# A change to a kernel

A Trainium2 kernel in Tile. Each change is traced through the code before it is run; then its result is given, and at the end why.

## The inputs

From the reference program:

~~~python
D_MODEL = 1024
BATCH = 1
SEQ = 512
DEPTH = 1
CHUNK = 64
MIX_WIDTH = D_MODEL
POOL_WIDTH = D_MODEL // 2
POOL_GROUPS = 4
POOL_GROUP_DIM = POOL_WIDTH // POOL_GROUPS
POOL_WINDOWS = (2, 4, 8, 16)
GDN_WIDTH = MIX_WIDTH - POOL_WIDTH
GDN_HEADS = 4
GDN_HEAD_DIM = GDN_WIDTH // GDN_HEADS
CONV_WIDTH = 4
D_FF = 4 * D_MODEL
EPS = 1e-6
IN_WIDTH = POOL_WIDTH + 4 * GDN_WIDTH + 2 * GDN_HEADS
DEPTH_2 = 2
N_MIXERS = 2
NEG_INF = -1e30
FORCE_SCORE = 1e9
N_HEADS = 16
HEAD_DIM = 64
N_KV_GROUPS = 4
HEADS_PER_GROUP = N_HEADS // N_KV_GROUPS
ATTN_WIDTH = N_HEADS * HEAD_DIM
KV_WIDTH = N_KV_GROUPS * HEAD_DIM
CMP_BLOCK = 32
CMP_STRIDE = 16
CMP_HIDDEN = 256
SEL_BLOCK = 64
SEL_TOPK = 16
WINDOW = 512
Q_BLOCK = 64
NSA_IN = ATTN_WIDTH + 6 * KV_WIDTH + 3 * N_HEADS + ATTN_WIDTH
SSM_WIDTH = D_MODEL
SSM_GROUP = 16
SSM_GROUPS = SSM_WIDTH // SSM_GROUP
SSM_STATE = 64
SCAN_CHUNK = 128
DT_MIN = 1e-3
DT_MAX = 1e-1
_drawn_inputs = setup_inputs
def setup_inputs(seed=0):
    out = dict(first_inputs(seed))
    for name, value in second_inputs(seed + 1).items():
        if name != "x":
            out[name + "_2"] = value
    return out
def setup_inputs(seed=0):
    import zlib
    import numpy as np
    out = dict(_drawn_inputs(seed))
    spreads = {}
    factors = {'norm_mix': 3.092,
     'gdn_norm': 7.112,
     'norm_mlp': 3.416,
     'l0_norm_2': 7.109,
     'l0_cmp_k_pe_2': 8.0,
     'l0_cmp_v_pe_2': 34.094,
     'l1_norm_2': 27.38,
     'l1_log_dt_2': 83.176,
     'l1_lambda_re_2': 200.0,
     'l1_lambda_im_2': 70.744,
     'l1_b_re_2': 139.92,
     'l1_b_im_2': 133.24,
     'l1_c_re_2': 130.688,
     'l1_c_im_2': 111.784,
     'final_norm_2': 23.804}
    for name, (base, spread) in spreads.items():
        noise = np.random.default_rng([zlib.crc32(name.encode()), seed]).standard_normal(out[name].shape)
        drawn = base * np.exp(spread * noise) if base else spread * noise
        out[name] = __import__('jax').numpy.asarray(drawn.astype(out[name].dtype))
    for name, factor in factors.items():
        out[name] = (out[name] * factor).astype(out[name].dtype)
    return out
~~~

## The kernel

This version passes the check below. Parts that the changes do not touch are left out, as marked.

~~~python
import math
from contextlib import ExitStack
import numpy as np
import concourse.bass as bass
import concourse.tile as tile
from concourse import mybir
F32 = mybir.dt.float32
F32R = mybir.dt.float32r
I32 = mybir.dt.int32
AF = mybir.ActivationFunctionType
ALU = mybir.AluOpType
AX = mybir.AxisListType
PSUM = bass.MemoryType.PSUM
EPS = 1e-6
MANUAL = {mybir.EngineType.SP, mybir.EngineType.PE}
ORDERED = MANUAL | {mybir.EngineType.DVE, mybir.EngineType.Activation, mybir.EngineType.Pool}
RUSH = 200
LATER = 4000
POOLED = (2, 3, 4, 5)
LATE = 1.1
SHARE = 0.5
BLOCKED = object()
def weave(tc, main, sides):
    t, owed, active = 0.0, 0.0, []
    while sides or active:
        for e in list(sides):
            if e[0]():
                sides.remove(e)
                active.append([t, e[1]])
        due = min(active, key=lambda e: e[0]) if active else None
        if due is None or due[0] > t or owed > 0.0:
            owed -= 0.22
            if next(main, BLOCKED) is BLOCKED:
                assert due is not None or any(e[0]() for e in sides)
                t, owed = max(t, due[0] if due else t), 0.0
            else:
                t += 0.22
            continue
        with tc.high_priority(RUSH):
            step = next(due[1], None)
        if step is None:
            active.remove(due)
        else:
            t += step[0]
            owed = max(owed, -0.22) + SHARE * step[0]
            due[0] = t + LATE * step[1]
    while next(main) is not BLOCKED:
        pass
class Job:
    def __init__(self, src, width, products=None, ready=None, cut=None, store=None, whole=False):
        self.src, self.width, self.products, self.ready, self.cut, self.store, self.whole = src, width, products, ready, cut, store, whole
class Kit:
    def __init__(self, tc, ctx, ident):
        self.tc, self.nc, self.ctx = tc, tc.nc, ctx
        self.consts = ctx.enter_context(tc.tile_pool(name="consts", bufs=1))
        ctx.enter_context(tc.tile_pool(name="pad", bufs=1, side="right")).tile([128, 8], F32, name="pad")
        self.wraw = ctx.enter_context(tc.tile_pool(name="wraw", bufs=2))
        self.whl = ctx.enter_context(tc.tile_pool(name="whl", bufs=2))
        self.state = ctx.enter_context(tc.tile_pool(name="state", bufs=1))
        self.work = ctx.enter_context(tc.tile_pool(name="work", bufs=2))
        self.psd = ctx.enter_context(tc.tile_pool(name="psd", bufs=3, space=PSUM))
        nc = self.nc
        self.ones = self.consts.tile([128, 128], F32, name="ones")
        nc.vector.memset(self.ones, 1.0)
        self.identr = self.consts.tile([128, 128], F32R, name="ident")
        nc.gpsimd.dma_start(self.identr, ident)
        self.ident = self.identr.bitcast(F32)
        self.hbuf = self.state.tile([128, 8, 512], F32, name="hbuf")
        self.xhbuf = self.state.tile([128, 8, 512], F32R, name="xhbuf")
        self.xlbuf = self.state.tile([128, 8, 512], F32R, name="xlbuf")
        self.h = [self.hbuf[:, k, :] for k in range(8)]
        self.xhi = [self.xhbuf[:, k, :] for k in range(8)]
        self.xlo = [self.xlbuf[:, k, :] for k in range(8)]
        self.xs = list(zip(self.xhi, self.xlo))
        self.ahead = 3
        self.jobs, self.later, self.raws, self.halves = [], [], {}, {}
        self.passes = self.steps()
    def load(self, src, width):
        raw = self.wraw.tile([128, width], F32, tag="raw", name="raw")
        dst = raw if len(src.shape) == 2 else raw.rearrange("p (m c) -> p m c", m=src.shape[1])
        self.nc.sync.dma_start(dst, src)
        return raw
    def halve(self, hi, lo, raw, a):
        s = slice(a, min(a + 512, raw.shape[1]))
        self.nc.scalar.copy(hi[:, s], raw[:, s])
        self.nc.vector.tensor_tensor(lo[:, s], raw[:, s], hi[:, s].bitcast(F32), ALU.subtract)
    def room(self, width, pool=None, tag=""):
        return [(pool or self.whl).tile([128, width], F32R, tag=n + tag, name=n, bufs=1 if pool else 2) for n in ("hi", "lo")]
    def weights(self, width, raw, *place):
        hi, lo = self.room(width, *place)
        with ExitStack() as order:
            for ins in self.behind:
                order.enter_context(self.tc.issue_after(ins.ins))
            for a in range(0, width, 512):
                self.halve(hi, lo, raw, a)
        return hi, lo
    behind = ()
    def dense_steps(self, halves, xs, done):
        hi, lo = halves
        kt = len(xs)
        ps = self.psd.tile([128, 512], F32, tag="ps", name="ps")
        mm = self.nc.tensor.matmul
        for k in range(kt):
            s = slice(k * 128, (k + 1) * 128)
            for n, (w, x) in enumerate(((hi, 0), (hi, 1), (lo, 0))):
                mm(ps, w[:, s], xs[k][x], start=k == 0 and n == 0, stop=k == kt - 1 and n == 2)
                if k == kt - 1 and n == 2:
                    done(ps)
                yield
    def queue(self, src, products=None, ready=None, width=1024, **kw):
        self.jobs.append(Job(src, width, products, ready, **kw))
        return self.jobs[-1]
    def fetch(self, t):
        if t < len(self.jobs) and t not in self.raws:
            self.raws[t] = self.load(self.jobs[t].src, self.jobs[t].width) if self.jobs[t].src is not None else None
    def cut(self, t):
        if t < len(self.jobs) and t not in self.halves:
            job = self.jobs[t]
            self.halves[t] = self.weights(job.width, self.raws[t], *(job.store() if job.store else ())) if job.src is not None else (None, None)
    def steps(self):
        raws, halves = self.raws, self.halves
        t = 0
        while True:
            if t == len(self.jobs):
                while self.later:
                    self.later.pop(0)()
                yield BLOCKED
                continue
            for ahead in range(self.ahead):
                self.fetch(t + ahead)
                if ahead < 2:
                    self.cut(t + ahead)
            while self.later:
                self.later.pop(0)()
            job = self.jobs[t]
            while job.products is None or job.ready and not job.ready():
                yield BLOCKED
            if job.cut:
                count, last = job.cut
# ... lines 140 to 175 left out
    def after(self, f, *args):
        self.later.append(lambda: f(*args))
# ... lines 178 to 300 left out
def mlp(K, wup, wdown, wcol, first, then, beside):
    nc, tc = K.nc, K.tc
    R, held = {}, []
    with tc.tile_pool(name="hid", bufs=2) as hp, tc.tile_pool(name="mt", bufs=2) as tp, \
            tc.tile_pool(name="mps", bufs=2, space=PSUM) as mps, tc.manual_schedule(engines=MANUAL):
# ... lines 306 to 336 left out
        K.norm_bank = lambda: mps.tile([128, 512], F32, tag="mps", name="nps")
        K.lead(K.norm_steps(wcol, R), R, held)
        K.norm_bank = None
# ... lines 340 to 387 left out
def gdn_chain(K, h, inputs, cst, G, gw, bank, result, mid):
# ... lines 389 to 566 left out
    S = None
    for i in range(4):
# ... lines 569 to 577 left out
        S = S2
# ... lines 579 to 600 left out
def block1(K, vec, wcol, W, V, mx, mixh, mixl, then):
# ... lines 602 to 604 left out
    with tc.tile_pool(name="gq", bufs=1) as gq, tc.tile_pool(name="gw", bufs=2) as gw, \
            tc.tile_pool(name="gps", bufs=5, space=PSUM) as gps:
# ... lines 607 to 824 left out
def nsa(K, norms, W, cst, first, then):
# ... lines 826 to 833 left out
    with ExitStack() as pools:
        def pool(name, bufs, **kw):
            return pools.enter_context(tc.tile_pool(name=name, bufs=bufs, reuse_waits="tile", **kw))
        nr, nq, nw = pool("nr", 1, side="right"), pool("nq", 1), pool("nw", 2)
# ... lines 838 to 863 left out
        def source(c, gp):
            def done(ps):
                t = scaled(ps, "src")
                for g2 in range(2):
                    K.after(move, KD[c][0:64, gp * 2 + g2, 0:512], t[halves[g2], :], p)
                    K.after(move, KD[c][64:128, gp * 2 + g2, 0:511], t[halves[g2], 1:512], p)
# ... lines 870 to 872 left out
        def key(b, gp):
            def done(ps):
# ... lines 875 to 879 left out
                for g2 in range(2):
                    for h in halves:
                        K.after(move, K1[b][h, gp * 2 + g2, cols], hi[halves[g2], :])
                        K.after(move, KL[b][h, gp * 2 + g2, cols], lo[halves[g2], :])
                K.after(seen.add, (b, gp))
            return xs, done
        def query(gp, r):
            def done(ps):
# ... lines 888 to 892 left out
                for g2 in range(2):
                    K.after(move, QS[gp][halves[g2], g2, :, r, :], hi[halves[g2], :].rearrange("p (i t) -> p i t", i=4))
                    K.after(move, QS[gp][halves[1 - g2], g2, :, r, :], lo[halves[g2], :].rearrange("p (i t) -> p i t", i=4))
                K.after(seen.add, ("q", gp, r))
# ... lines 897 to 902 left out
        def gate(gp, r):
            def done(ps):
# ... lines 905 to 909 left out
                if gp:
                    K.after(move, szd[r], z)
                    K.after(seen.add, ("zd", r))
                    K.after(fetch_gates)
# ... lines 914 to 940 left out
        def four(c, q):
            for jt in range(q * 4, q * 4 + 4):
                K.after(blocks, c, jt)
# ... lines 944 to 1228 left out
def kept(t):
    S = {n: t[:, a:b] for n, (a, b) in KEPT.items()}
# ... lines 1231 to 1238 left out
def s5_params(K, P, W, sc, keep):
    nc = K.nc
    S = kept(keep)
# ... lines 1242 to 1363 left out
class Prepared:
    def __init__(self, K, sd):
        self.K = K
# ... lines 1367 to 1369 left out
    def steps(self, W, consts):
        K = self.K
        nc, tc = K.nc, K.tc
        with ExitStack() as stack:
            def pool(name, bufs, **kw):
                return stack.enter_context(tc.tile_pool(name=name, bufs=bufs, reuse_waits="tile", **kw))
            yield NORM
            keep_p = pool("spk", 1, side="right")
# ... lines 1378 to 1383 left out
            P = temps.enter_context(tc.tile_pool(name="spt", bufs=1, side="right"))
# ... lines 1385 to 1399 left out
            self.sw = pool("spw", 1, side="right")
# ... lines 1401 to 1419 left out
    def matrices(self, b):
        sw, p = self.sw, self.K.nc.gpsimd
        bb, rc = self.bb[:, b * 13:b * 13 + 12], self.rc[:, b * 12:b * 12 + 12]
        F = sw.tile([128, 8, 8, 16], F32, name="F")
        F2 = sw.tile([128, 8, 9, 16], F32, tag="F2", name="F2")
# ... lines 1425 to 1428 left out
        V = sw.tile([128, 8, 9, 16], F32, name="V", bufs=2)
        V2 = sw.tile([128, 8, 9, 16], F32, tag="F2", name="V2")
# ... lines 1431 to 1435 left out
    def turn(self, F):
        nc = self.K.nc
        Wt = self.sw.tile([128, 2, 4, 128], F32, name="Wt")
# ... lines 1439 to 1444 left out
    def lags(self, b, V):
# ... lines 1446 to 1453 left out
        kd = self.sw.tile([128, 2, 128], F32, name="kd")
# ... lines 1455 to 1458 left out
    def phases(self, b):
        nc, S, sw = self.K.nc, self.S, self.sw
        v = nc.vector
        f0, f1, rd = (sw.tile([128, 4, 64], F32, name=n) for n in ("f0", "f1", "rd"))
        def bc(t, n):
            return t[:, b * 8:b * 8 + 4, None].to_broadcast([128, 4, n])
        io = self.sc[:, None, 0:64].to_broadcast([128, 4, 64])
        v.tensor_tensor(f0, io, bc(S["phh"], 64), ALU.mult)
        v.tensor_tensor(f1, io, bc(S["phl"], 64), ALU.mult)
        v.tensor_tensor(rd, f0, f1, ALU.add)
        v.tensor_scalar(rd, rd, MAGIC, MAGIC, ALU.add, ALU.subtract)
        v.tensor_tensor(f0, f0, rd, ALU.subtract)
        v.tensor_tensor(f0, f0, f1, ALU.add)
        v.tensor_scalar(f0, f0, 0.5, -0.5, ALU.min, ALU.max)
        C = sw.tile([128, 3, 4, 64], F32, name="C")
        nc.scalar.activation(f1, f0, AF.Abs)
        nc.scalar.activation(C[:, 0], f1, AF.Sin, bias=self.hp, scale=-6.2831845)
        nc.scalar.activation(C[:, 1], f0, AF.Sin, scale=6.2831845)
        nc.scalar.activation(C[:, 2], f0, AF.Sin, scale=-6.2831845)
        return C
class S5:
    def __init__(self, K, W, P):
        self.K, self.W, self.P = K, W, P
        self.made, self.Uc, self.T = {}, {}, {}
    def begin(self):
        stack = self.inner = ExitStack()
        K = self.K
        nc, tc = K.nc, K.tc
        def pool(name, bufs, **kw):
            return stack.enter_context(tc.tile_pool(name=name, bufs=bufs, reuse_waits="tile", **kw))
        self.sd = pool("sd", 1, space=bass.MemoryType.DRAM)
        self.sp = sp = pool("sp", 1)
        self.sps = pool("sps", 2, space=PSUM)
        self.D1 = [self.sd.tile([128, 512], F32, name=f"D1{b}") for b in range(8)]
        self.D2 = [self.sd.tile([128, 512], F32, name=f"D2{b}") for b in range(8)]
        self.sw = pool("sw", 2)
        self.rho = sp.tile([128, 64], F32, name="rho")
        nc.gpsimd.dma_start(self.rho, self.P.rho)
        self.dec = [sp.tile([128, 4, 64], F32, name=f"dec{b}") for b in range(3)]
        self.Xs = [sp.tile([128, 2, 4, 64], F32, name=f"Xs{b}") for b in range(2)]
        for t in self.dec:
            nc.gpsimd.memset(t[:, :, 0:1], 0.0)
        for t in self.Xs:
            nc.gpsimd.memset(t[:, :, :, 0:1], 0.0)
        for b in range(3):
            self.load(b)
    def load(self, b):
        t = self.sw.tile([128, MADE], F32, name="made", bufs=3)
        self.K.nc.gpsimd.dma_start(t, self.P.D[b])
        self.made[b] = made(t)
    def bank2(self, name):
        return self.sps.tile([128, 2, 512], F32, tag="two", name=name)
    def toeplitz(self, b):
        T = self.T[b] = self.sw.tile([128, 2, 4, 128], F32, name="T", bufs=2)
        src = self.P.DK[b].rearrange("(g c) h n -> c h g n", g=4)
        for j in range(8):
            (self.K.nc.scalar if j % 2 else self.K.nc.sync).dma_start(T[j * 16:j * 16 + 16], src[0:16, :, :, (7 - j) * 16:(7 - j) * 16 + 128])
    def state(self, b):
        K, sw = self.K, self.sw
        nc = K.nc
        mm = nc.tensor.matmul
        v, p = nc.vector, nc.gpsimd
        Wt, V, CS = self.made[b]
        C, S2, dec = CS[:, 0], CS[:, 1:3], self.dec[b % 3]
        nc.scalar.copy(dec[:, :, 1:64], self.rho[:, b * 8:b * 8 + 4, None].to_broadcast([128, 4, 63]))
        Uc = self.Uc[b]
        pw = self.sps.tile([128, 2, 256], F32, tag="one", name="pw", bufs=1)
        for x in range(2):
            for g in range(4):
                for h in range(2):
                    s = slice(h * 64, h * 64 + 64)
                    mm(pw[s, x, g * 64:g * 64 + 64], Wt[:, x, g, s], Uc[:, h * 4 + g, :], start=True, stop=True, tile_position=(0, h * 64))
        Cb = C.rearrange("p g n -> p (g n)")[:, None, :].to_broadcast([128, 2, 256])
        Sf = S2.rearrange("p x g n -> p x (g n)")
        m1 = sw.tile([128, 2, 256], F32, name="m1", bufs=1)
        m2 = sw.tile([128, 2, 256], F32, name="m2", bufs=1)
        v.tensor_tensor(m1, pw, Cb, ALU.mult)
        v.tensor_tensor(m2, pw[:, ::-1], Sf, ALU.mult)
        v.tensor_tensor(m1, m1, m2, ALU.add)
        Z = sw.tile([128, 2, 256], F32, name="Z", bufs=1)
        df = dec.rearrange("p g n -> p (g n)")
        for x in range(2):
            v.tensor_tensor_scan(Z[:, x], df, m1[:, x], 0.0, ALU.mult, ALU.add)
        X = self.Xs[b % 2]
        m3 = sw.tile([128, 2, 256], F32, name="m3", bufs=1)
        m4 = sw.tile([128, 2, 256], F32, name="m4", bufs=1)
        v.tensor_tensor(m3, Z, Cb, ALU.mult)
        v.tensor_tensor(m4, Z[:, ::-1], Sf, ALU.mult)
        m3v, m4v = (t.rearrange("p x (g n) -> p (x g) n", g=4) for t in (m3, m4))
        v.tensor_tensor(X.rearrange("p x g n -> p (x g) n")[:, :, 1:64], m3v[:, :, 0:63], m4v[:, :, 0:63], ALU.subtract)
    def output(self, b):
        K, sw = self.K, self.sw
        nc = K.nc
        mm = nc.tensor.matmul
        V = self.made.pop(b)[1]
        T = self.T.pop(b)
        Uc = self.Uc.pop(b)
        X = self.Xs[b % 2]
        py = self.py = self.bank2("py")
        for g in range(4):
            gs = slice(g * 128, g * 128 + 128)
            for h in range(2):
                mm(py[h * 64:h * 64 + 64, 0, gs], Uc[:, h * 4 + g, :], T[:, h, g, :], start=g == 0, stop=False, tile_position=(0, h * 64))
        yield
        for g in range(4):
            gs = slice(g * 128, g * 128 + 128)
            for x in range(2):
                for h in range(2):
                    s = slice(h * 64, h * 64 + 64)
                    mm(py[s, 0, gs], X[s, x, g, :], V[s, x * 4 + g, 1:9, :].rearrange("p j c -> p (j c)"), start=False, stop=(g, x) == (3, 1), tile_position=(h * 64, h * 64))
        self.yt = sw.tile([128, 512], F32, name="yt", bufs=1)
        nc.scalar.copy(self.yt, py[:, 0])
        yield
    def finish(self, b):
        K, sw, py = self.K, self.sw, self.py
        nc = K.nc
        for g in range(4):
            gs = slice(g * 128, g * 128 + 128)
            nc.tensor.transpose(py[:, 1, gs], self.yt[:, gs], self.K.ident)
        yc = sw.tile([128, 2, 4, 64], F32, name="yc", bufs=1)
        nc.scalar.copy(yc, py[:, 1].rearrange("p (g h n) -> p h g n", g=4, h=2))
        nc.scalar.dma_start(self.D2[b], yc.rearrange("p h g n -> p (h g n)"))
        yield
    def run(self, wcol, stack, first, last):
        K, W = self.K, self.W
        nc, tc = K.nc, K.tc
        szp = stack.enter_context(tc.tile_pool(name="sz", bufs=1, side="right", reuse_waits="tile"))
        sz = szp.tile([128, 8, 512], F32, name="szs")
        yh, yl = (szp.tile([128, 8, 512], F32R, name=n) for n in ("yh", "yl"))
        R, held, ys, os, ga, silu, kept_w, banks, sums, got = {}, [], [], [], {}, {}, {}, {}, {}, {}
        def chunks(b):
            self.Uc[b] = self.sw.tile([128, 8, 64], F32, name="Uc", bufs=3)
            nc.sync.dma_start(self.Uc[b].rearrange("p g n -> p (g n)"), self.D1[b])
        def inputs(b):
            def done(ps):
                u = self.sw.tile([128, 512], F32, name="u", bufs=3)
                nc.vector.tensor_tensor(u, ps, R["rstd"], ALU.mult)
                K.after(nc.sync.dma_start, self.D1[b].rearrange("(j c) (g n) -> (c g) j n", j=8, n=64), u.rearrange("p (j n) -> p j n", j=8))
            return K.xs, K.hold(R, held, done)
        def gates(m):
            return K.xs, lambda ps: nc.vector.tensor_tensor(sz[:, m, :], ps, R["rstd"], ALU.mult)
        def glu(m, half):
            def done(ps):
                if not half:
                    ga[m] = ps
                    return
                s = so.tile([128, 512], F32, name="s")
                nc.scalar.activation(s, ps, AF.Sigmoid)
                for n in range(m + 1 if m else 0, min(m + 2, 8)):
                    r = silu[n] = so.tile([128, 512], F32, name="r")
                    tc.keep_in_program_order(nc.scalar.activation(r, sz[:, n, :], AF.Sigmoid))
                    nc.gpsimd.tensor_tensor(r, r, sz[:, n, :], ALU.mult)
                oh, ol = K.xs[m]
                (nc.gpsimd if m < 7 else nc.vector).tensor_tensor(s, s, silu.pop(m), ALU.mult)
                nc.vector.tensor_tensor(s, ga.pop(m), s, ALU.mult)
                ins = K.split(oh, ol, s)
                sums["split"] = ins
                os.append((oh, ol))
            return ys, done
        def tokens(m, a):
            return K.h[m].rearrange("p (n j) -> p j n", j=8)[:, 4 * a:4 * a + 4, :]
        def passes(m, a, ks):
            hi, lo = kept_w[m]
            for k in ks:
                s = slice(k * 128, k * 128 + 128)
                for n, (w, x) in enumerate(((hi, 0), (hi, 1), (lo, 0))):
                    nc.tensor.matmul(banks[m][:, 0:256], w[:, s], os[k][x][:, a * 256:a * 256 + 256], start=k == 0 and n == 0, stop=k == 7 and n == 2)
                    yield
        def out(m, a):
            def product(hi, lo):
                if a == 0:
                    kept_w[m] = hi, lo
                    K.behind = sums["split"] if m < 5 else ()
                banks[m] = K.psd.tile([128, 512], F32, tag="ps", name="ps")
                yield from passes(m, a, range(7 if a == 0 and m < 2 else 8))
                if a == 0 and m == 0:
                    return
                if a == 0 and m == 1:
                    for x in range(2):
                        yield from passes(x, a, (7,))
                        add(x, a)
                else:
                    add(m, a)
            return product
        def add(m, a):
            ps = banks.pop(m)
            hv = tokens(m, a)
            nc.vector.tensor_tensor(hv, hv, ps[:, 0:256].rearrange("p (j n) -> p j n", j=4), ALU.add)
            t = K.work.tile([128, 512], F32, tag="sq", name="sq")[:, 0:256]
            nc.scalar.activation(t.rearrange("p (j n) -> p j n", j=4), hv, AF.Square)
            nc.scalar.activation(hv, hv, AF.Copy, scale=last[0][:, m:m + 1])
            if m == 0:
                sums[a] = [K.work.tile([128, 512], F32, tag="rstd", name="sum", bufs=2)[:, 0:256]]
                nc.vector.tensor_copy(sums[a][0], t)
            elif m < 7:
                nc.vector.tensor_tensor(sums[a][0], sums[a][0], t, ALU.add)
            else:
                sums[a].append(t)
        def norm_out(a):
            yield 0.0, 3.0
            ps = fps.tile([128, 512], F32, tag="f", name="fs")
            for n, t in enumerate(sums[a]):
                for i in range(2):
                    nc.tensor.matmul(ps[:, i:i + 1], t[:, i * 128:i * 128 + 128], K.ones[:, 0:1], start=i == 0 and n == 0, stop=i == 1 and n == 1)
            x = so.tile([128, 2], F32, name="fv")
            nc.vector.tensor_scalar(x, ps[:, 0:2], 1.0 / 1024, EPS, ALU.mult, ALU.add)
            r = so.tile([128, 2], F32, name="fr")
            q, t = (so.tile([128, 2], F32, name="f" + n) for n in "qt")
            nc.vector.reciprocal(q, x)
            nc.scalar.activation(q, q, AF.Sqrt)
            nc.vector.tensor_tensor(t, q, q, ALU.mult)
            nc.vector.scalar_tensor_tensor(t, x, -0.5, t, ALU.mult, ALU.mult)
            nc.vector.scalar_tensor_tensor(r, t, 1.5, q, ALU.add, ALU.mult)
            yield 0.2, 6.8
            d = K.work.tile([128, 4, 128], F32, tag="acc", name="fd", bufs=1)[:, 0:2, :]
            nc.vector.tensor_tensor(d, K.ident[:, None, :].to_broadcast([128, 2, 128]), r[:, :, None].to_broadcast([128, 2, 128]), ALU.mult)
            two = [fps.tile([128, 512], F32, tag="f", name="fp")[:, 0:256] for _ in range(2)]
            for ps in two:
                nc.tensor.matmul(ps, K.ones, d.rearrange("p i t -> p (i t)"), start=True, stop=True)
            rstd = so.tile([128, 256], F32, name="frstd")
            nc.scalar.copy(rstd, ps)
# ... lines 1680 to 1713 left out
        K.queue(None, [out(m, 1) for m in range(8)])
        def side(b):
# ... lines 1716 to 1725 left out
        with tc.manual_schedule(engines=MANUAL):
# ... lines 1727 to 1736 left out
            for b in range(8):
                for _ in side(b):
# ... lines 1739 to 1750 left out
            with tc.tile_pool(name="so", bufs=2, reuse_waits="tile") as so, \
                    tc.tile_pool(name="fps", bufs=3, space=PSUM, reuse_waits="tile") as fps:
                weave(tc, K.passes, [(lambda a=a: len(sums.get(a, ())) == 2, norm_out(a)) for a in range(2)])
def hybrid_stack(tc, W, out):
    nc = tc.nc
    with ExitStack() as ctx:
        K = Kit(tc, ctx, W["cst"][:, C_ID:C_ID + 128])
# ... lines 1758 to 1760 left out
        with tc.tile_pool(name="mix", bufs=1) as mx:
# ... lines 1762 to 1767 left out
        prepared = Prepared(K, ctx.enter_context(tc.tile_pool(name="spd", bufs=1, space=bass.MemoryType.DRAM)))
        mlp(K, W["wup"], W["wdown"], col["norm_mlp"], ups, lambda: keys.extend(K.queue(W["n_kv"][m]) for m in range(2)), prepared.steps(state, W["sc"]))
        with tc.tile_pool(name="nc1", bufs=1) as cp:
# ... lines 1771 to 1849 left out
~~~

## The check

Each version is built for the chip and then run in the instruction-level simulator with its race detector on. The run must end, and the outputs must be finite and agree with the reference within bounds. A version can fail by a data race, a semaphore race, a deadlock, NaN or inf, wrong values, a read of memory that it has not written, or a refusal by the build. The simulator fills memory that was never written with NaN and refuses most reads of bytes that still belong to an earlier tile. Tile gives a tile its slot at its first write; tiles of one tag take their slots in the order in which the code first writes them, while other ready work may be reordered; a deadlock over slots is found when the kernel is built.

## Change 1, to the kernel above

~~~diff
--- before.py
+++ after.py
@@ -1593,7 +1593,9 @@
             def done(ps):
                 u = self.sw.tile([128, 512], F32, name="u", bufs=3)
                 nc.vector.tensor_tensor(u, ps, R["rstd"], ALU.mult)
-                K.after(nc.sync.dma_start, self.D1[b].rearrange("(j c) (g n) -> (c g) j n", j=8, n=64), u.rearrange("p (j n) -> p j n", j=8))
+                self.Uc[b] = self.sw.tile([128, 8, 64], F32, name="Uc", bufs=3)
+                for j in range(8):
+                    K.after(nc.sync.dma_start, self.Uc[b][j * 16:j * 16 + 16].rearrange("p g n -> p (g n)"), u[:, j * 64:j * 64 + 64])
             return K.xs, K.hold(R, held, done)
         def gates(m):
             return K.xs, lambda ps: nc.vector.tensor_tensor(sz[:, m, :], ps, R["rstd"], ALU.mult)
~~~

### Trace

1. The diff has one hunk, in `inputs(b).done`.
 - Removed: the queued store of `u` into `self.D1[b]` through `"(j c) (g n) -> (c g) j n"`.
 - Added: `self.Uc[b] = self.sw.tile([128, 8, 64], F32, name="Uc", bufs=3)`.
 - Added: eight queued `nc.sync.dma_start` calls from `u[:, j * 64:j * 64 + 64]` into `self.Uc[b][j * 16:j * 16 + 16]`, flattened to `p (g n)`.
 - Touched: DRAM tiles `D1[0..7]`, pool tag `Uc` in `sw` (3 slots), `u` (3 slots) and the dictionary `self.Uc`. No PSUM bank and no hand-written semaphore changes.

2. Does the direct copy carry the right numbers? The removed store puts `u[c*8+g, j*64+n]` at `D1[b][j*16+c, g*64+n]`, and `chunks` copies D1 row for row into Uc.
 - New copy, j=0: destination rows 0..15 by 512 columns, source 128 partitions by columns 0..63. Both sides hold 8192 elements.
 - In flat order, destination (c, g, n) is c*512+g*64+n, and source (q, n) is q*64+n, so q = c*8+g.
 - j=3 uses rows 48..63 and columns 192..255; j=7 uses rows 112..127 and columns 448..511.
 All 128 rows are covered, with the old mapping, if the elements are paired in flat order.

3. Are the operands legal? The destination is `[16, 512]` and the source `[128, 64]`. Both are SBUF fp32, and each has its partition in dim 0 with steps inside the row afterwards, so the Trainium skill's rule that a DMA's SBUF side takes its partition from dim 0 is kept. The shapes differ although the counts agree. The Trainium skill does not say whether the builder accepts unequal shapes, so this stays open as a possible earlier refusal.

4. Are the eight lambdas bound correctly? `K.after(f, *args)` appends `lambda: f(*args)`. The slices of `u` and `self.Uc[b]` are evaluated at the call, so j does not slip to 7 and the captured tile is the one just made. The late execution is harmless to the values.

5. Who reads that new tile? `state` takes `Uc = self.Uc[b]`, and `output` takes `self.Uc.pop(b)`. Both look the name up when they run. The remaining assignment to that name is in the unchanged `chunks`:
 `self.Uc[b] = self.sw.tile([128, 8, 64], F32, name="Uc", bufs=3)`
 `nc.sync.dma_start(self.Uc[b].rearrange("p g n -> p (g n)"), self.D1[b])`
 A call of `chunks(b)` after `done` replaces the directly filled tile with another one.

6. Is `chunks` still called? The call lines, presumably in `side` or just after it, are left out. In the passing version the printed lines have no other assignment of `self.Uc[b]`, and `state(b)` indexes it. They have no other reader of `D1[b]` either. So the passing version needs that call, and the diff does not touch the left-out callers. The call stands.

7. Who now writes `D1[b]`? `begin` only declares it: `self.sd.tile([128, 512], F32, name=f"D1{b}")`. The removed `K.after` line was its writer; `finish` writes `D2[b]`, a separate tile. For b=0, `chunks(0)` reads all 128 by 512 elements of `D10` with no earlier write. The same holds for b=4 and b=7. Waiting longer cannot help, since no producer remains. The simulator holds NaN there, or the tile has no written contents at all.

8. Could the slots of `Uc` lock first? Each b now creates two tiles in three slots. The tile from `done` has only its eight DMA writes and no reader, so it can be released once they land. The tile from `chunks` lives until the matmuls of `output`. The printed lines show no cycle. The eight transfers of `u` are accesses that Tile tracks, so reuse of a `u` slot waits for them.

9. If the read itself were let through, the NaN would go from `Uc` into `mm(pw[...], Wt[...], Uc[:, h * 4 + g, :])` in `state` and into `py` in `output`. That is a consequence of the same read.

10. Weighing: the direct copy has the right index map, but the reload in `chunks` stays and takes over the name. Its source lost its only printed writer, on every schedule. The unequal DMA shapes are a possible earlier refusal, resting on unknown builder behaviour, and rank below. The forecast is a failure at the read of never-written `D1[b]`, first met at b=0.

Verdict before the run: it reads memory that it has not written, or goes out of bounds (chance of passing: 6 in 100).

### Result

The version produced NaN or inf.

~~~text
NonfiniteError: D10_10823 has 65536 nan elements, 100%
~~~

## Trying a fix

Step 7 found it: `D10` is `D1[0]`, and its 65536 nan elements, 100%, are the whole 128 by 512 tile left without a writer. Step 5's reload must take `u` directly, keeping the passing version's place and lifetime for `Uc`; emptying `chunks` would lengthen that lifetime.

~~~diff
--- before.py
+++ after.py
@@ -1588,13 +1588,13 @@
         R, held, ys, os, ga, silu, kept_w, banks, sums, got = {}, [], [], [], {}, {}, {}, {}, {}, {}
         def chunks(b):
+            u = self.Uc[b]
             self.Uc[b] = self.sw.tile([128, 8, 64], F32, name="Uc", bufs=3)
-            nc.sync.dma_start(self.Uc[b].rearrange("p g n -> p (g n)"), self.D1[b])
+            for j in range(8):
+                nc.sync.dma_start(self.Uc[b][j * 16:j * 16 + 16].rearrange("p g n -> p (g n)"), u[:, j * 64:j * 64 + 64])
         def inputs(b):
             def done(ps):
                 u = self.sw.tile([128, 512], F32, name="u", bufs=3)
                 nc.vector.tensor_tensor(u, ps, R["rstd"], ALU.mult)
-                self.Uc[b] = self.sw.tile([128, 8, 64], F32, name="Uc", bufs=3)
-                for j in range(8):
-                    K.after(nc.sync.dma_start, self.Uc[b][j * 16:j * 16 + 16].rearrange("p g n -> p (g n)"), u[:, j * 64:j * 64 + 64])
+                self.Uc[b] = u
             return K.xs, K.hold(R, held, done)
         def gates(m):
~~~

`chunks` now fills all 128 rows of `Uc` from `u` and nothing reads `D1`. `Uc` keeps its three slots and its old lifetime, and SBUF does not grow. The risk is `u`, now held until `chunks(b)`: should the input jobs run more than three blocks ahead of the left-out calls, its three slots could lock. The unequal DMA shapes already passed the build, so flat pairing is likely. Chance of passing: 72 in 100.

The patched version passed the check.

The run confirms the values and that three `u` slots suffice; it was not run on a chip. The patch cures the fault and keeps the direct copy. It gives up the early copies queued in `done`, so each `u` stays held until `chunks(b)`. That the input jobs might run too far ahead of the left-out calls was a guess; no lock appeared. The declaration of `self.D1` in `begin`, now without a printed use, could go.

## Why change 1 failed

The rule comes from the check's text: never-written memory is filled with NaN, so a tile must keep a writer for as long as a reader remains. Before the change, the queued store filled `D1[b]` through `"(j c) (g n) -> (c g) j n"`, and the reload in `chunks` depended on it. By the code a chip would be harmed too: `Uc` would hold whatever that DRAM contained, and `state` and `output` multiply with it.

The trace in hindsight. The forecast was right in cause and place: the read at b=0, met as NaN contents and not as a refused access. Step 7 decided it, resting on step 5. Step 6 rested on left-out callers of `chunks`; the message settles that the read happens. Step 3's doubt about `[16, 512]` against `[128, 64]` and step 2's mapping are settled by the patched version, which makes the same eight copies and passes against the reference. Step 8's view that the slots do not lock agrees with the failing version having got past the build. Step 9's spread into `pw` and `py` was not run, as the report came at the source tile.

To carry over. When a change replaces a round trip through a DRAM tile by a direct copy, list every remaining reader of that DRAM tile and every later assignment of the destination's name; a leftover reload reads unwritten bytes and hides the direct copy.
